# A change to a kernel

A Trainium2 kernel in Tile. Each change is traced through the code before it is run; then its result is given, and at the end why.

## The inputs

From the reference program:

~~~python
D_MODEL = 2048
BATCH = 1
SEQ = 256
DEPTH = 2
DEC_BATCH = 8
DEC_SEQ = 8
PAST_LEN = 2048
PAGE_SIZE = 128
GLA_HEADS = 4
GLA_KEY_DIM = D_MODEL // 2
GLA_VAL_DIM = D_MODEL
GLA_HEAD_K = GLA_KEY_DIM // GLA_HEADS
GLA_HEAD_V = GLA_VAL_DIM // GLA_HEADS
GLA_GATE_RANK = 16
GLA_GATE_TAU = 16.0
GLA_CHUNK = 64
GLA_IN_WIDTH = 2 * GLA_KEY_DIM + 2 * GLA_VAL_DIM + GLA_GATE_RANK
SG_WIDTH = D_MODEL
SG_GROUPS = 8
SG_GROUP_DIM = SG_WIDTH // SG_GROUPS
SG_CHUNK = 128
D_FF = 4 * D_MODEL
N_MIXERS = 2
N_GLA = (DEPTH + 1) // 2
N_SG = DEPTH // 2
DEEPNORM_ALPHA = (2.0 * DEPTH) ** 0.25
DEEPNORM_BETA = (8.0 * DEPTH) ** -0.25
LN_EPS = 1e-5
HEAD_NORM_EPS = 1e-6
kernel_name = "gla_gmlp_hybrid_deepnorm_step"
_drawn_inputs = setup_inputs
def setup_inputs(seed: int = 0) -> dict:
    key = jax.random.key(seed)
    ks = jax.random.split(key, 24)
    nrm = lambda k, shape, s: jax.random.normal(k, shape, jnp.float32) * s
    return {
        "x_prompt": nrm(ks[0], (BATCH, SEQ, D_MODEL), 1.0),
        "x_sample": nrm(ks[1], (DEC_BATCH, DEC_SEQ, D_MODEL), 1.0),
        "state_gla": nrm(ks[2], (N_GLA, DEC_BATCH, GLA_HEADS, GLA_HEAD_K, GLA_HEAD_V), 1.0),
        "gla_w_in": nrm(ks[3], (N_GLA, D_MODEL, GLA_IN_WIDTH), D_MODEL ** -0.5),
        "gla_w_gate": nrm(ks[4], (N_GLA, GLA_GATE_RANK, GLA_KEY_DIM), GLA_GATE_RANK ** -0.5),
        "gla_b_gate": nrm(ks[5], (N_GLA, GLA_KEY_DIM), 0.1),
        "gla_norm_g": 1.0 + nrm(ks[6], (N_GLA, GLA_HEADS, GLA_HEAD_V), 0.02),
        "gla_w_out": nrm(ks[7], (N_GLA, GLA_VAL_DIM, D_MODEL), GLA_VAL_DIM ** -0.5 * DEEPNORM_BETA),
        "sg_w_in": nrm(ks[8], (N_SG, D_MODEL, 2 * SG_WIDTH), D_MODEL ** -0.5),
        "sg_b_in": nrm(ks[9], (N_SG, 2 * SG_WIDTH), 0.02),
        "sg_v_norm_g": 1.0 + nrm(ks[10], (N_SG, SG_WIDTH), 0.02),
        "sg_v_norm_b": nrm(ks[11], (N_SG, SG_WIDTH), 0.02),
        "sg_w_spatial": nrm(ks[12], (N_SG, SG_GROUPS, SG_CHUNK, SG_CHUNK), SG_CHUNK ** -0.5),
        "sg_b_spatial": 1.0 + nrm(ks[13], (N_SG, SG_GROUPS, SG_CHUNK), 0.02),
        "sg_w_out": nrm(ks[14], (N_SG, SG_WIDTH, D_MODEL), SG_WIDTH ** -0.5 * DEEPNORM_BETA),
        "mlp_w1": nrm(ks[15], (DEPTH, D_MODEL, D_FF), D_MODEL ** -0.5),
        "mlp_w2": nrm(ks[16], (DEPTH, D_FF, D_MODEL), D_FF ** -0.5 * DEEPNORM_BETA),
        "ln1_g": 1.0 + nrm(ks[17], (DEPTH, D_MODEL), 0.02),
        "ln1_b": nrm(ks[18], (DEPTH, D_MODEL), 0.02),
        "ln2_g": 1.0 + nrm(ks[19], (DEPTH, D_MODEL), 0.02),
        "ln2_b": nrm(ks[20], (DEPTH, D_MODEL), 0.02),
    }
def setup_inputs(seed=0):
    import zlib
    import numpy as np
    out = dict(_drawn_inputs(seed))
    spreads = {}
    factors = {'gla_norm_g': 22.099, 'sg_v_norm_g': 8.079, 'sg_v_norm_b': 8.262, 'sg_b_spatial': 26.13}
    for name, (base, spread) in spreads.items():
        noise = np.random.default_rng([zlib.crc32(name.encode()), seed]).standard_normal(out[name].shape)
        drawn = base * np.exp(spread * noise) if base else spread * noise
        out[name] = __import__('jax').numpy.asarray(drawn.astype(out[name].dtype))
    for name, factor in factors.items():
        out[name] = (out[name] * factor).astype(out[name].dtype)
    return out
~~~

## The kernel

This version passes the check below.

~~~python
from contextlib import ExitStack
import concourse.bass as bass
import concourse.tile as tile
from concourse import mybir
from concourse._compat import with_exitstack
from concourse.masks import make_identity
F32 = mybir.dt.float32
F32R = mybir.dt.float32r
I32 = mybir.dt.int32
AF = mybir.ActivationFunctionType
ALU = mybir.AluOpType
AX = mybir.AxisListType
P = 128
D = 2048
KT = D // P
TP = 256
DB, DS = 8, 8
T = TP + DB * DS
TW = T + 2
H = 4
DK, DV = 256, 512
CH = 64
NCH = TP // CH
ALPHA = (2.0 * 2) ** 0.25
LN_EPS = 1e-5
HEAD_EPS = 1e-6
TAU = 16.0
UK = 4
UN = 256
NU = KT // UK
WARM = 9
LINE = 64
BIG = KT * T + LINE
V_BG, V_NG = 0, 8
V_L1G, V_L1B, V_L2G, V_L2B = 24, 56, 88, 120
V_SB, V_SG, V_SBB = 152, 184, 200
V_N = 216
class Ring:
    def __init__(self, pool, tag):
        self.pool, self.tag, self.gap = pool, tag, False
    def part(self, p, name):
        t = self.pool.tile([P, UK, UN], F32R, tag=p + self.tag, name=name)
        if not self.gap:
            self.pool.tile([P, LINE // 4], F32, tag="gap", name=name + "_gap", bufs=1)
            self.gap = True
        return t
class Side:
    def __init__(self, steps, units):
        self.steps, self.units = list(steps), units
    def __call__(self):
        n = -(-len(self.steps) // max(self.units, 1))
        self.units -= 1
        for _ in range(n):
            self.steps.pop(0)()
    def flush(self):
        while self.steps:
            self.steps.pop(0)()
@with_exitstack
def step_kernel(ctx: ExitStack, tc: tile.TileContext, A):
    nc = tc.nc
    uid = [0]
    def nm(s):
        uid[0] += 1
        return f"{s}_{uid[0]}"
    cp = ctx.enter_context(tc.tile_pool(name="cp", bufs=1))
    big = ctx.enter_context(tc.tile_pool(name="big", bufs=1))
    wraw = ctx.enter_context(tc.tile_pool(name="wraw", bufs=3))
    wa = ctx.enter_context(tc.tile_pool(name="wa", bufs=4))
    mm = ctx.enter_context(tc.tile_pool(name="mm", bufs=4, space=bass.MemoryType.PSUM))
    gls = ExitStack()
    gl = gls.enter_context(tc.tile_pool(name="gl", bufs=4, space=bass.MemoryType.PSUM))
    mx = None
    rings = [Ring(wa, "a")]
    turn = [0]
    banks = [0]
    units = [0]
    def mmtile(n=T):
        if mx is not None:
            banks[0] = (banks[0] + 1) % 6
        return (mx if banks[0] > 3 else mm).tile([P, n], F32, tag="mm", name=nm("mm"), padded_shape=[P, 512])
    def gltile(n=512):
        return gl.tile([P, n], F32, tag="gl", name=nm("gl"), padded_shape=[P, 512])
    vec = cp.tile([P, V_N], F32, tag="vec", name="vec")
    nc.gpsimd.dma_start(vec[:], A["vec"])
    ident = cp.tile([P, P], F32, tag="ident", name="ident")
    make_identity(nc, ident[:])
    ones = cp.tile([P, P], F32, tag="ones", name="ones")
    nc.vector.memset(ones[:], 1.0)
    ones_r = cp.tile([P, P], F32R, tag="ones_r", name="ones_r")
    nc.vector.memset(ones_r[:].bitcast(F32), 1.0)
    eps_l = cp.tile([P, 1], F32, tag="epsl", name="eps_l")
    nc.vector.memset(eps_l[:], LN_EPS)
    eps_h = cp.tile([P, 1], F32, tag="epsh", name="eps_h")
    nc.vector.memset(eps_h[:], HEAD_EPS)
    cp.tile([P, LINE - 8], F32, tag="fill", name="fill")
    def col(c):
        return vec[:, c : c + 1]
    def unit(w, row0, q, col0, ring):
        raw = wraw.tile([P, UK, UN], F32, tag="raw", name=nm("raw"))
        src = w[row0 // (UK * P) + q, col0 // UN]
        hi = ring.part("h", nm("wh"))
        lo = ring.part("l", nm("wl"))
        units[0] += 1
        step = 2 if units[0] <= 2 else UK
        for k in range(0, UK, step):
            nc.sync.dma_start(raw[:, k : k + step, :], src[:, k : k + step, :])
        step = 1 if units[0] == 1 else step
        for k in range(0, UK, step):
            ks = slice(k, k + step)
            if units[0] == 1:
                before_unit(k)
            nc.scalar.copy(hi[:, ks, :], raw[:, ks, :])
            nc.vector.tensor_sub(lo[:, ks, :], raw[:, ks, :], hi[:, ks, :].bitcast(F32))
        return hi, lo
    def warm_up():
        ps = gltile(P)
        for _ in range(WARM):
            nc.tensor.matmul(ps[:], ones[:], ones[:], start=True, stop=True)
    def next_ring():
        turn[0] += 1
        return rings[turn[0] % len(rings)]
    def mm3(ps, wh, wl, kk, n, rh, rl, k, c0, cn, first, last):
        s = slice(n * P, (n + 1) * P)
        x_h, x_l = rh[:, k, c0 : c0 + cn], rl[:, k, c0 : c0 + cn]
        nc.tensor.matmul(ps, wl[:, kk, s], x_h, start=first, stop=False)
        nc.tensor.matmul(ps, wh[:, kk, s], x_l, start=False, stop=False)
        nc.tensor.matmul(ps, wh[:, kk, s], x_h, start=False, stop=last)
    def group(w, row0, cols, rh, rl, evict, side=None, width=T, before=None):
        ps = [mmtile(width) for _ in range(2 * len(cols))]
        for q in range(NU):
            if before is not None:
                before(q)
            for i, c in enumerate(cols):
                wh, wl = unit(w, row0, q, c, next_ring())
                for n in range(2):
                    for kk in range(UK):
                        k = q * UK + kk
                        mm3(ps[2 * i + n][:], wh, wl, kk, n, rh, rl, k, 0, width, k == 0, k == KT - 1)
                if side is not None:
                    side()
        for n in range(2 * len(cols)):
            evict(n, ps[n])
    def rsqrt(out, src, scale, eps, eps_t, pool):
        w = pool.tile([P, T], F32, tag="nw", name=nm("nw"), bufs=1)
        y = pool.tile([P, T], F32, tag="ny", name=nm("ny"), bufs=1)
        nc.scalar.activation(y[:], src, AF.Abs_reciprocal_sqrt, bias=eps_t[:], scale=scale)
        nc.vector.tensor_scalar(w[:], src, -0.5 * scale, -0.5 * eps, op0=ALU.mult, op1=ALU.add)
        nc.vector.tensor_mul(w[:], w[:], y[:])
        nc.vector.tensor_mul(w[:], w[:], y[:])
        nc.vector.scalar_tensor_tensor(out, w[:], 1.5, y[:], op0=ALU.add, op1=ALU.mult)
    lp = l2 = z = None
    w_in = A["gla_w_in"]
    C_Q, C_K, C_V, C_R = 0, H * DK, 2 * H * DK, 2 * H * DK + H * DV
    def bigtile(tag, dt, name, width=T):
        t = (lp if tag == "b1" else big).tile([P, BIG], dt, tag=tag, name=nm(name))
        start = LINE // 2 if width == T else 0
        return t[:, start : start + KT * width].rearrange("p (k t) -> p k t", t=width)
    def parts(pair, name, width=T):
        return bigtile(pair + "0", F32R, name + "h", width), bigtile(pair + "1", F32R, name + "l", width)
    xh, xl = parts("a", "x")
    o_all = bigtile("b0", F32, "o_all")
    gst = ExitStack()
    gp = gst.enter_context(tc.tile_pool(name="gp", bufs=1))
    g2 = gst.enter_context(tc.tile_pool(name="g2", bufs=2))
    g3 = gst.enter_context(tc.tile_pool(name="g3", bufs=4))
    xT = A["xT"].rearrange("(k p) t -> p k t", p=P)
    def x_in(q):
        raws = []
        for k in range(4 * q, 4 * q + 4, 2):
            raw = g3.tile([P, 2, DV], F32, tag="st", name=nm("xr"))
            (nc.sync if q else nc.scalar).dma_start(raw[:, :, 0:T], xT[:, k : k + 2, :])
            raws.append(raw)
        return raws
    def x_parts(ks, xr):
        nc.scalar.copy(xh[:, ks, 0:T], xr)
        nc.vector.tensor_sub(xl[:, ks, 0:T], xr, xh[:, ks, 0:T].bitcast(F32))
    def load_x(q):
        for i, raw in enumerate(x_in(q)):
            x_parts(slice(4 * q + 2 * i, 4 * q + 2 * i + 2), raw[:, :, 0:T])
    first_x = x_in(0)
    def before_unit(k):
        x_parts(slice(k, k + 1), first_x[k // 2][:, k % 2 : k % 2 + 1, 0:T])
    smask = gp.tile([P, T], F32, tag="smask", name="smask")
    nc.vector.memset(smask[:], 1.0)
    nc.vector.memset(smask[:, 0:TP:CH], 0.0)
    nc.vector.memset(smask[:, TP:T:DS], 0.0)
    W0, W1 = TP, TP - P
    mf = gp.tile([P, DV], F32, tag="kip", name="mf")[:, 0 : W0 + W1]
    nc.gpsimd.memset(mf, 1.0)
    for c0, w in ((0, W0), (W0, W1)):
        nc.gpsimd.affine_select(out=mf[:, c0 : c0 + w], in_=mf[:, c0 : c0 + w], compare_op=ALU.is_ge, fill=0.0,
                                base=0, pattern=[[1, w]], channel_multiplier=-1)
    mask_p = gp.tile([P, W0 + W1], I32, tag="maskp", name="mask_p")
    nc.vector.tensor_copy(mask_p[:], mf)
    ms2 = []
    for c in range(2):
        m = gp.tile([P, 4, DS], F32, tag=f"ms{c}", name=f"ms{c}")
        nc.gpsimd.memset(m[:], 1.0)
        nc.gpsimd.affine_select(out=m[:], in_=m[:], compare_op=ALU.is_ge, fill=0.0, base=-DS * c,
                                pattern=[[-32, 4], [0, DS]], channel_multiplier=1)
        nc.gpsimd.affine_select(out=m[:], in_=m[:], compare_op=ALU.is_ge, fill=0.0, base=DS * c,
                                pattern=[[32, 4], [1, DS]], channel_multiplier=-1)
        ms2.append(m)
    nc.vector.tensor_add(ms2[0][:], ms2[0][:], ms2[1][:])
    mask_s = gp.tile([P, 4, DS], I32, tag="masks", name="mask_s")
    nc.vector.tensor_copy(mask_s[:], ms2[0][:])
    scp = gp.tile([P, W0 + W1], F32, tag="scp", name="scp")
    nc.gpsimd.memset(scp[:], 0.0)
    scs = gp.tile([P, 2, 32], F32, tag="scs", name="scs")
    nc.gpsimd.memset(scs[:], 0.0)
    scst = gp.tile([P, 2, P], F32R, tag="scst", name="scst")
    nc.gpsimd.memset(scst[:].bitcast(F32), 0.0)
    QW = P + DS
    qm = gp.tile([P, 2, DB * QW], F32R, tag="qm", name="qm")
    nc.gpsimd.memset(qm[:].bitcast(F32), 0.0)
    fac = gp.tile([P, 2, 9], F32, tag="fac", name="fac")
    nc.vector.memset(fac[:], 1.0)
    kz = gp.tile([P, 4, 2, 2, P], F32R, tag="kz", name="kz")
    nc.gpsimd.memset(kz[:].bitcast(F32), 0.0)
    glow = gp.tile([96, T], F32R, tag="glow", name="glow")
    wgr = gp.tile([P, 2, TP], F32, tag="sq", name="wgr")[:, 0, :].rearrange("p (k n) -> p k n", n=16)
    wg2 = gp.tile([96, H * DK], F32R, tag="wg2", name="wg2")
    def load_gates():
        nc.sync.dma_start(wgr, A["gla_w_low"])
        wgr2 = gp.tile([P, 4, DV], F32, tag="vtp", name="wgr2")[:].rearrange("p a b -> p (a b)")[:, 0 : H * DK]
        for i in range(6):
            nc.sync.dma_start(wgr2[16 * i : 16 * (i + 1), :], A["gla_w_gate"])
        nc.scalar.copy(wg2[:], wgr2[0:96])
        nc.vector.tensor_sub(wg2[64:96, :], wgr2[64:96], wg2[64:96, :].bitcast(F32))
    def low_gate():
        wgp = []
        for i in range(2):
            t = g3.tile([P, 2, DV], F32R, tag="st", name=nm("wgp"))
            v = t[:].rearrange("p a (b c) -> p (a b) c", c=P)
            nc.vector.memset(t[:].bitcast(F32), 0.0)
            ks = slice(8 * i, 8 * i + 8)
            v3 = v[:, :, 0:96].rearrange("p k (c h n) -> p k c h n", c=3, h=2)
            w3 = wgr[:, ks, :].unsqueeze(2).to_broadcast([P, 8, 3, 16])
            nc.scalar.copy(v3[:, :, :, 0, :], w3)
            nc.vector.tensor_sub(v3[:, :, :, 1, :], w3, v3[:, :, :, 0, :].bitcast(F32))
            wgp.append(v)
        ps = gltile(T)
        for k in range(KT):
            lhs = wgp[k // 8][:, k % 8, :]
            nc.tensor.matmul(ps[:], lhs, xl[:, k, 0:T], start=(k == 0), stop=False)
            nc.tensor.matmul(ps[:], lhs, xh[:, k, 0:T], start=False, stop=(k == KT - 1))
        nc.scalar.copy(glow[:], ps[0:96, :])
        nc.vector.tensor_sub(glow[32:64, :], ps[32:64, :], glow[32:64, :].bitcast(F32))
    S0 = A["state"]
    SO = A["o_state_s"]
    def bc4(ap):
        return ap.rearrange("p (b o t) -> p b o t", b=DB, o=1)
    def pairs(t):
        return t[:].rearrange("p (a v f) -> p a v f", a=2, v=2)
    def chunks(ap):
        return ap.rearrange("p (n w) -> p n w", w=CH)
    def gather(dst, blk, q, queue=nc.gpsimd):
        n = blk.shape[1] // P
        src = blk.rearrange("p (n q f) -> p n q f", q=4, f=32)
        out = dst.rearrange("p (n i f) -> p n i f", i=4, f=32)
        for i in range(4):
            queue.dma_start(out[32 * q : 32 * (q + 1), :, i, :], src[32 * i : 32 * (i + 1), :, q, :])
    class Head:
        def __init__(hd, h):
            hd.h = h
            hd.eb, hd.ei, hd.ee = {}, {}, {}
        def tiles(hd):
            hd.qd = gp.tile([P, 2, T], F32, tag="qd", name=nm("qd"))
            hd.qx = gp.tile([P, 2, 5 * CH], F32, tag="qx", name=nm("qx"))
            hd.kip = gp.tile([P, 2, TP], F32, tag="kip", name=nm("kip"))
            hd.kte = gp.tile([P, 2, T], F32, tag="kte", name=nm("kte"))
            hd.kis = gp.tile([P, 2, DB, 4, DS], F32, tag="kis", name=nm("kis"))
            hd.ktp = gp.tile([P, 2, 2, P], F32, tag="ktp", name=nm("ktp"))
            hd.va = gp.tile([P, 2, 2, 2, 2, P], F32, tag="vtp", name=nm("va"))
        def vt_prompt(hd, vt, blk):
            return hd.va[:, vt // 2, 0, vt % 2, blk, :]
        def v_prompt(hd, blk):
            return hd.va[:, :, 0, :, blk, :]
        def v_sample(hd, g):
            return hd.va[:, :, 1, :, g, :].bitcast(F32R)
        def gate_logits(hd):
            hd.dec = g2.tile([P, 2, NCH + DB], F32, tag="dec", name=nm("dec"))
            for kt in range(2):
                hd.eb[kt] = g2.tile([P, T], F32, tag="eb", name=nm("eb"))
                hd.ei[kt] = g2.tile([P, T], F32, tag="ei", name=nm("ei"))
                f = 2 * hd.h + kt
                ps = gltile(T)
                nc.tensor.matmul(ps[:], wg2[:, f * P : (f + 1) * P], glow[:], start=True, stop=True)
                nc.scalar.activation(hd.eb[kt][:], ps[:], AF.Abs, bias=col(V_BG + f))
                nc.vector.tensor_scalar(hd.ei[kt][:], ps[:], col(V_BG + f), 0.0, op0=ALU.add, op1=ALU.min)
            for kt in range(2):
                nc.scalar.activation(hd.eb[kt][:], hd.eb[kt][:], AF.Exp, scale=-1.0)
        def gate_sums(hd):
            for kt in range(2):
                b = g = hd.eb[kt]
                mn = hd.ei[kt]
                hd.ee[kt] = ee = g2.tile([P, T], F32, tag="ee", name=nm("ee"))
                nc.scalar.activation(g[:], g[:], AF.Ln, bias=1.0)
                nc.vector.tensor_sub(mn[:], mn[:], g[:])
                nc.vector.tensor_tensor_scan(b[:], smask[:], mn[:], 0.0, op0=ALU.mult, op1=ALU.add)
                for c0, n, w in ((0, NCH, CH), (TP, DB, DS)):
                    v = b[:, c0 : c0 + n * w].rearrange("p (n w) -> p n w", w=w)
                    nc.vector.tensor_sub(
                        ee[:, c0 : c0 + n * w].rearrange("p (n w) -> p n w", w=w),
                        v[:, :, w - 1 : w].to_broadcast([P, n, w]),
                        v,
                    )
        def gate_decays(hd):
            for kt in range(2):
                eb, ei, ee = hd.eb[kt], hd.ei[kt], hd.ee[kt]
                nc.scalar.activation(ei[:], eb[:], AF.Exp, scale=-1.0 / TAU)
                nc.scalar.activation(eb[:], eb[:], AF.Exp, scale=1.0 / TAU)
                nc.scalar.activation(ee[:], ee[:], AF.Exp, scale=1.0 / TAU)
                nc.vector.tensor_copy(hd.dec[:, kt, 0:NCH], eb[:, CH - 1 : TP : CH])
                nc.vector.tensor_copy(hd.dec[:, kt, NCH:], eb[:, TP + DS - 1 : T : DS])
            hd.factors()
        def factors(hd):
            d1, d2, d3 = (hd.dec[:, :, c : c + 1] for c in (1, 2, 3))
            nc.vector.tensor_copy(fac[:, :, 1:2], d1)
            nc.vector.tensor_mul(fac[:, :, 2:3], d1, d2)
            nc.vector.tensor_copy(fac[:, :, 4:5], d2)
            nc.vector.tensor_copy(fac[:, :, 7:8], d3)
            nc.vector.tensor_mul(fac[:, :, 6:7], d2, d3)
            nc.vector.tensor_mul(fac[:, :, 5:6], fac[:, :, 2:3], d3)
        def blocks(hd, pool, tag):
            return pool.tile([P, 4, TP], F32, tag=tag, name=nm("blk"))
        def ev_k(hd, kt, ps):
            ei, ee = hd.ei[kt], hd.ee[kt]
            kte = hd.kte[:, kt, :]
            nc.vector.tensor_mul(kte, ps[:], ee[:])
            nc.vector.tensor_mul(hd.kip[:, kt, :], ps[:, 0:TP], ei[:, 0:TP])
            nc.vector.tensor_mul(
                hd.kis[:, kt],
                bc4(ps[:, TP:T]).to_broadcast([P, DB, 4, DS]),
                bc4(ei[:, TP:T]).to_broadcast([P, DB, 4, DS]),
            )
            kend = g2.tile([P, TP], F32, tag="vfm", name=nm("kend"), bufs=1)
            nc.vector.tensor_mul(chunks(kend[:]), chunks(kte[:, 0:TP]),
                                 fac[:, kt, 5:9].unsqueeze(2).to_broadcast([P, NCH, CH]))
            kst = g2.tile([P, DB, 4, DS], F32, tag="vst", name=nm("kst"))
            two = [P, DB, 2, DS]
            hi = kst[:, :, 0:2, :]
            nc.scalar.copy(hi.bitcast(F32R), bc4(kte[:, TP:T]).to_broadcast(two))
            nc.vector.tensor_sub(kst[:, :, 2:4, :], bc4(kte[:, TP:T]).to_broadcast(two), hi)
            if kt == 0:
                hd.kb = hd.blocks(gp, "blk")
            nc.vector.transpose(hd.kb[:, kt, :], kend[:])
            nc.vector.transpose(hd.kb[:, 2 + kt, :], kst[:].rearrange("p b c t -> p (b c t)"))
            if kt == 1:
                for q in range(4):
                    hd.gather_kz(q)
        def gather_kz(hd, q):
            kb = hd.kb[:].rearrange("p a b -> p (a b)")
            gather(kz[:, q].bitcast(F32).rearrange("p k b f -> p (k b f)"), kb[:, 2 * TP :], q, nc.gpsimd)
        def gather_k(hd, q):
            kb = hd.kb[:].rearrange("p a b -> p (a b)")
            gather(hd.ktp[:].rearrange("p k b f -> p (k b f)"), kb[:, 0 : 2 * TP], q, nc.sync if hd.h == H - 1 else nc.gpsimd)
        def ev_q(hd, kt, ps):
            qd = hd.qd[:, kt, :]
            nc.vector.scalar_tensor_tensor(qd, ps[:], DK ** -0.5, hd.eb[kt][:], op0=ALU.mult, op1=ALU.mult)
            qx = chunks(hd.qx[:, kt, :])
            for c0, n in ((0, 3), (3, 2)):
                nc.vector.tensor_mul(qx[:, c0 : c0 + n, :], chunks(qd[:, (NCH - n) * CH : TP]),
                                     fac[:, kt, c0 : c0 + n].unsqueeze(2).to_broadcast([P, n, CH]))
            qs = qd[:, TP:T].rearrange("p (b t) -> p b t", t=DS)
            qv = qm[:, kt, :].rearrange("p (b w) -> p b w", w=QW)
            nc.scalar.copy(qv[:, :, 0:DS], qs)
            nc.vector.tensor_sub(qv[:, :, DB * DS : DB * DS + DS], qs, qv[:, :, 0:DS].bitcast(F32))
        def ev_v(hd, vt, ps):
            if vt % 2 == 0:
                hd.vb[vt // 2] = hd.blocks(*((g3, "st") if vt else (gp, "blk")))
            vb = hd.vb[vt // 2]
            nc.vector.transpose(vb[:, vt % 2, :], ps[:, 0:TP])
            vst = g2.tile([P, DB, 4, DS], F32, tag="vst", name=nm("vst"))
            two = [P, DB, 2, DS]
            hi = vst[:, :, 0::2, :]
            nc.scalar.copy(hi.bitcast(F32R), bc4(ps[:, TP:T]).to_broadcast(two))
            nc.vector.tensor_sub(vst[:, :, 1::2, :], bc4(ps[:, TP:T]).to_broadcast(two), hi)
            hd.vst.append(vst)
            if vt % 2:
                for v in range(2):
                    nc.vector.transpose(vb[:, 2 + v, :], hd.vst.pop(0)[:].rearrange("p b c t -> p (b c t)"))
        def gather_v(hd, i):
            for q in range(4):
                gather(hd.va[:, i].rearrange("p c v b f -> p (c v b f)"),
                          hd.vb[i][:].rearrange("p a b -> p (a b)"), q)
        def project_kq(hd, side):
            h = hd.h
            def ev(n, ps):
                if n == 0:
                    side.flush()
                (hd.ev_k if n < 2 else hd.ev_q)(n % 2, ps)
            group(w_in, 0, (C_K + h * DK, C_Q + h * DK), xh, xl, ev, side)
        def project_v(hd, side):
            c = C_V + hd.h * DV
            hd.vb, hd.vst = {}, []
            def ev(n, ps):
                if n == 2:
                    if hd.h:
                        side.flush()
                    hd.tiles()
                    hd.gather_v(0)
                hd.ev_v(n, ps)
                if n == 3:
                    hd.gather_v(1)
            if hd.h == 0:
                group(w_in, 0, (c, c + UN), xh, xl, ev, side)
            else:
                for v0 in (0, 2):
                    group(w_in, 0, (c + v0 * P,), xh, xl, lambda n, ps, v0=v0: ev(v0 + n, ps), side)
        def project_r(hd, side):
            hd.sr = []
            def ev(n, ps):
                sr = g2.tile([P, T], F32, tag="sr", name=nm("sr"), bufs=4)
                nc.scalar.activation(sr[:], ps[:], AF.Silu)
                hd.sr.append(sr)
            for v0 in (0, 2):
                group(w_in, 0, (C_R + hd.h * DV + v0 * P,), xh, xl, ev, side)
        def weigh(hd):
            for n in range(4):
                f = 4 * hd.h + n
                o = o_all[:, f, 0:T]
                nc.vector.scalar_tensor_tensor(o, o, col(V_NG + f), hd.sr[n][:], op0=ALU.mult, op1=ALU.mult)
        def finish(hd):
            for n in range(4):
                o = o_all[:, 4 * hd.h + n, 0:T]
                nc.vector.tensor_mul(o, o, hd.rs[:])
        def prompt_scores(hd):
            pc = gltile(W0 + W1)
            for kt in range(2):
                for c in range(NCH):
                    rows = slice((c % 2) * CH, (c % 2 + 1) * CH)
                    d0 = c * CH if c < 2 else W0 + (c - 2) * CH
                    nc.tensor.matmul(pc[rows, d0 : d0 + CH], hd.kip[:, kt, c * CH : (c + 1) * CH],
                                     hd.qd[:, kt, c * CH : (c + 1) * CH], start=(kt == 0 and c < 2),
                                     stop=(kt == 1 and c == NCH - 1))
                    if c < NCH - 1:
                        w = (NCH - 1 - c) * CH
                        rhs = hd.qd[:, kt, TP - CH : TP] if c == 2 else hd.qx[:, kt, 3 * CH * c : 3 * CH * c + w]
                        nc.tensor.matmul(pc[rows, d0 + CH : d0 + CH + w], hd.kte[:, kt, c * CH : (c + 1) * CH], rhs,
                                         start=False, stop=(kt == 1 and c == 2))
            for r0, a, b in ((0, 0, W0 + W1), (CH, CH, W0), (CH, W0 + CH, W0 + W1)):
                rows = slice(r0, r0 + CH)
                nc.vector.copy_predicated(scp[rows, a:b], mask_p[rows, a:b], pc[rows, a:b])
        def prompt_o(hd, i):
            h = hd.h
            if i == 0:
                hd.s1 = gp.tile([P, T], F32, tag="s1", name=nm("s1"))
            s1 = hd.s1
            po = gltile()
            pv = po[:].rearrange("p (v t) -> p v t", t=TP)
            for v in range(2):
                vt = 2 * i + v
                nc.tensor.matmul(pv[:, v, :], hd.vt_prompt(vt, 0), scp[:, 0:W0], start=(v == 0), stop=False)
                nc.tensor.matmul(pv[:, v, P:TP], hd.vt_prompt(vt, 1), scp[:, W0:], start=False, stop=(v == 1))
            nc.scalar.copy(o_all[:, 4 * h + 2 * i : 4 * h + 2 * i + 2, 0:TP], pv)
            sq = gp.tile([P, 2, TP], F32, tag="sq", name=nm("sq"))
            nc.scalar.activation(sq[:], pv, AF.Square)
            if i == 0:
                nc.vector.tensor_add(s1[:, 0:TP], sq[:, 0, :], sq[:, 1, :])
            else:
                for v in range(2):
                    nc.vector.tensor_add(s1[:, 0:TP], s1[:, 0:TP], sq[:, v, :])
        def prompt_state(hd, kt):
            if kt == 0:
                hd.S = g3.tile([P, 2, DV], F32, tag="st", name=nm("S"))
            pu = gltile()
            for blk in range(2):
                nc.tensor.matmul(pairs(pu), hd.ktp[:, kt, blk, :], hd.v_prompt(blk),
                                 start=(blk == 0), stop=(blk == 1))
            nc.scalar.copy(hd.S[:, kt, :], pu[:])
            if kt == 1:
                nc.gpsimd.dma_start(A["o_state_p"][hd.h].rearrange("(k p) v -> p k v", p=P), hd.S[:])
        def sample_scores(hd):
            hd.st = {}
            hd.load(0)
            hd.load(1)
            for g in range(2):
                pc = gltile(32)
                for kt in range(2):
                    ki = hd.kis[:, kt].rearrange("p b c t -> p (b c t)")
                    nc.tensor.matmul(pc[:], ki[:, g * P : (g + 1) * P],
                                     hd.qd[:, kt, TP + 32 * g : TP + 32 * (g + 1)], start=(kt == 0), stop=(kt == 1))
                nc.vector.copy_predicated(scs[:, g, :], mask_s[:].rearrange("p a b -> p (a b)"), pc[:])
                hi = scst[:, g, 32 * g : 32 * (g + 1)]
                nc.scalar.copy(hi, scs[:, g, :])
                nc.vector.tensor_sub(scst[:, g, 64 + 32 * g : 64 + 32 * (g + 1)], scs[:, g, :], hi.bitcast(F32))
        def load(hd, b):
            hd.st[b] = g3.tile([P, 2, DV], F32, tag="st", name=nm("st"))
            nc.sync.dma_start(hd.st[b][:], S0[b, hd.h].rearrange("(k p) v -> p k v", p=P))
        def sample_first(hd):
            hd.po = gltile()
            for g in range(2):
                nc.tensor.matmul(pairs(hd.po), scst[:, g, :], hd.v_sample(g), start=(g == 0), stop=False)
        def sample_step(hd, b, kt):
            g, i = b // 4, b % 4
            if kt == 0 and b + 2 < DB:
                hd.load(b + 2)
            st, po = hd.st[b], hd.po
            sth = g2.tile([P, DV], F32R, tag="sth", name=nm("sth"))
            stl = g2.tile([P, DV], F32R, tag="stl", name=nm("stl"))
            nc.scalar.copy(sth[:], st[:, kt, :])
            nc.vector.tensor_sub(stl[:], st[:, kt, :], sth[:].bitcast(F32))
            for part in (stl, sth):
                nc.tensor.matmul(po[:], qm[:, kt, b * P : (b + 1) * P], part[:], start=False,
                                 stop=(b == DB - 1 and kt == 1 and part is sth))
            pu = gltile()
            nc.tensor.matmul(pairs(pu), kz[:, i, kt, g, :], hd.v_sample(g), start=True, stop=True)
            nc.vector.scalar_tensor_tensor(st[:, kt, :], st[:, kt, :], hd.dec[:, kt, NCH + b : NCH + b + 1],
                                           pu[:], op0=ALU.mult, op1=ALU.add)
            if kt == 1:
                nc.gpsimd.dma_start(SO[b, hd.h].rearrange("(k p) v -> p k v", p=P), st[:])
        def sample_o(hd):
            h, s1 = hd.h, hd.s1
            os_ = gp.tile([P, DV], F32, tag="sq", name=nm("os"))
            nc.scalar.copy(os_[:], hd.po[:])
            pt = gltile()
            for vt in range(4):
                nc.tensor.transpose(pt[:, vt * P : (vt + 1) * P], os_[:, vt * P : (vt + 1) * P], ident[:])
            pv = pt[:].rearrange("p (v c t) -> p v c t", v=4, c=2)
            o_s = o_all[:, 4 * h : 4 * h + 4, TP:T]
            nc.scalar.copy(o_s, pv[:, :, 0, :])
            nc.vector.tensor_add(o_s, o_s, pv[:, :, 1, :])
            sq = g2.tile([P, 4, DB * DS], F32, tag="vfm", name=nm("sq"), bufs=1)
            nc.scalar.activation(sq[:], o_s, AF.Square)
            nc.vector.tensor_reduce(s1[:, TP:T], sq[:].rearrange("p v t -> p t v"), axis=AX.X, op=ALU.add)
            pr = gltile(T)
            nc.tensor.matmul(pr[:], ones[:], s1[:], start=True, stop=True)
            hd.rs = gp.tile([P, T], F32, tag="rs", name=nm("rs"))
            rsqrt(hd.rs[:], pr[:], 1.0 / DV, HEAD_EPS, eps_h, gp)
        def steps(hd):
            yield hd.sample_scores
            yield hd.prompt_scores
            yield hd.sample_first
            sample = [lambda b=b, kt=kt: hd.sample_step(b, kt) for b in range(DB) for kt in range(2)]
            prompt = {0: lambda: hd.prompt_o(0), 2: lambda: hd.prompt_o(1),
                      12: lambda: hd.prompt_state(0), 14: lambda: hd.prompt_state(1)}
            for i, x in enumerate(sample):
                if i in prompt:
                    yield prompt[i]
                yield (lambda x=x, q=i - 4: (hd.gather_k(q), x())) if 0 <= i - 4 < 4 else x
            yield hd.sample_o
            yield hd.weigh
            yield hd.finish
    hds = [Head(h) for h in range(H)]
    warm_up()
    for h, hd in enumerate(hds):
        gates = [hd.gate_logits, hd.gate_sums, hd.gate_decays]
        if h == 0:
            side = Side([lambda: None, lambda: load_x(1), lambda: None, lambda: load_x(2), lambda: load_gates(),
                         lambda: load_x(3), low_gate, *gates], 4 * NU)
            hd.project_v(side)
            hd.project_kq(side)
        else:
            hd.project_v(side)
            hd.project_kq(Side(gates, 2 * NU))
        side = Side(hd.steps(), 2 * NU + (2 * NU if h < H - 1 else 2))
        hd.project_r(side)
    oh, ol = parts("a", "o")
    def split_o(ks):
        for k in ks:
            nc.scalar.copy(oh[:, k, 0:T], o_all[:, k, 0:T])
            nc.vector.tensor_sub(ol[:, k, 0:T], o_all[:, k, 0:T], oh[:, k, 0:T].bitcast(F32))
    def second_half():
        nonlocal lp, l2, z, gl, mx
        side.flush()
        split_o(range(4 * (H - 1), 4 * H))
        gst.close()
        gls.close()
        gl = ctx.enter_context(tc.tile_pool(name="gs", bufs=2, space=bass.MemoryType.PSUM))
        mx = ctx.enter_context(tc.tile_pool(name="mx", bufs=2, space=bass.MemoryType.PSUM))
        banks[0] = 3
        lp = ctx.enter_context(tc.tile_pool(name="lp", bufs=1))
        l2 = ctx.enter_context(tc.tile_pool(name="l2", bufs=2))
        wb = ctx.enter_context(tc.tile_pool(name="wb", bufs=4))
        rings.append(Ring(wb, "b"))
        wb.tile([P, LINE // 4], F32, tag="fill", name="fill_b", bufs=1)
        z = lp.tile([P, KT, T], F32, tag="z", name="z")
        lp.tile([P, 3 * LINE // 4], F32, tag="fill", name="fill_l")
        for q in range(2):
            nc.gpsimd.dma_start(z[:, 8 * q : 8 * q + 8, :], xT[:, 8 * q : 8 * q + 8, :])
    class Norm:
        def __init__(self, src, vg, vb, raw=None, last=False):
            self.src, self.vg, self.vb, self.last = src, vg, vb, last
            self.A = lp.tile([P, T], F32, tag="stA", name=nm("stA"))
            self.Q = lp.tile([P, T], F32, tag="stQ", name=nm("stQ"))
            self.c = lp.tile([P, T], F32, tag="stc", name=nm("stc"))
            self.raw = None
            if raw is not None:
                self.raw = gh, gl_ = parts(raw, "dg", TW)
            if raw is not None and not last:
                for j, v in enumerate((vg, vb)):
                    one = slice(T + j, T + j + 1)
                    full = vec[:, v : v + KT].unsqueeze(2)
                    nc.scalar.copy(gh[:, :, one], full)
                    nc.vector.tensor_sub(gl_[:, :, one], full, gh[:, :, one].bitcast(F32))
        def square(self, j):
            s = l2.tile([P, T], F32, tag="s", name=nm("s"))
            nc.scalar.activation(s[:], self.src[:, j, 0:T], AF.Square)
            return s
        def total(self, x):
            hi = l2.tile([P, T], F32R, tag="r", name=nm("hi"))
            lo = l2.tile([P, T], F32R, tag="f", name=nm("lo"))
            nc.scalar.copy(hi[:], x)
            nc.vector.tensor_sub(lo[:], x, hi[:].bitcast(F32))
            p = gltile(T)
            nc.tensor.matmul(p[:], ones_r[:], lo[:], start=True, stop=False)
            nc.tensor.matmul(p[:], ones_r[:], hi[:], start=False, stop=not self.last)
            return p
        def take(self, j):
            A_, Q_, d = self.A[:], self.Q[:], self.src[:, j, 0:T]
            s = self.square(j) if j else None
            if j == 0:
                nc.scalar.copy(A_, d)
                nc.scalar.activation(Q_, d, AF.Square)
            elif j < KT - 2 or not self.last:
                nc.vector.tensor_add(A_, A_, d)
                nc.vector.tensor_add(Q_, Q_, s[:])
            if j == KT - (3 if self.last else 1):
                self.pA, self.pQ = self.total(A_), self.total(Q_)
            if j >= KT - 2 and self.last:
                nc.tensor.matmul(self.pA[:], ones[:], d, start=False, stop=(j == KT - 1))
                nc.tensor.matmul(self.pQ[:], ones[:], s[:], start=False, stop=(j == KT - 1))
            if self.raw is not None:
                gh, gl_ = self.raw[0][:, j, 0:T], self.raw[1][:, j, 0:T]
                g = 1.0 if self.last else col(self.vg + j)
                nc.scalar.activation(gh, d, AF.Identity, scale=g)
                nc.vector.scalar_tensor_tensor(gl_, d, g, gh.bitcast(F32), op0=ALU.mult, op1=ALU.subtract)
        def add(self, j):
            h_ = KT // 2
            if j == 0:
                return
            if j == 1:
                nc.vector.tensor_add(self.A[:], self.src[:, 0, 0:T], self.src[:, 1, 0:T])
            elif j < h_ - 1:
                nc.vector.tensor_add(self.A[:], self.A[:], self.src[:, j, 0:T])
            elif j >= h_:
                self.take(j)
            else:
                a = l2.tile([P, T], F32R, tag="r", name=nm("a"))
                nc.vector.tensor_add(a[:], self.A[:], self.src[:, j, 0:T])
                p = gltile(T)
                nc.tensor.matmul(p[:], ones_r[:], a[:], start=True, stop=True)
                nc.scalar.activation(self.c[:], p[:], AF.Copy, scale=1.0 / (h_ * P))
                for i in range(h_):
                    nc.vector.tensor_sub(self.src[:, i, 0:T], self.src[:, i, 0:T], self.c[:])
                    self.take(i)
        def close(self, between=lambda: None):
            m2 = l2.tile([P, T], F32, tag="m2", name=nm("m2"), bufs=1)
            self.nd = lp.tile([P, T], F32, tag="nd", name=nm("nd"))
            self.rstd = lp.tile([P, T], F32, tag="rstd", name=nm("rstd"))
            nc.scalar.activation(m2[:], self.pA[:], AF.Square, scale=1.0 / D)
            nc.scalar.activation(self.nd[:], self.pA[:], AF.Copy, scale=-1.0 / D)
            nc.vector.scalar_tensor_tensor(m2[:], self.pQ[:], 1.0 / D, m2[:], op0=ALU.mult, op1=ALU.subtract)
            between()
            rsqrt(self.rstd[:], m2[:], 1.0, LN_EPS, eps_l, l2)
        def apply(self, j, yh=None, yl=None):
            y = self.src[:, j, 0:T]
            t = l2.tile([P, T], F32, tag="t", name=nm("t"), bufs=3)
            nc.vector.tensor_add(t[:], self.nd[:], y)
            nc.vector.scalar_tensor_tensor(t[:], t[:], col(self.vg + j), self.rstd[:], op0=ALU.mult, op1=ALU.mult)
            if yh is not None:
                nc.scalar.activation(yh[:, j, 0:T], t[:], AF.Identity, bias=col(self.vb + j))
            nc.scalar.activation(y, t[:], AF.Identity, bias=col(self.vb + j))
            if yh is not None:
                nc.vector.tensor_sub(yl[:, j, 0:T], y, yh[:, j, 0:T].bitcast(F32))
        def correct(self, ps):
            wgb = l2.tile([P, 2], F32, tag="wgb", name=nm("wgb"), bufs=4)
            nc.scalar.copy(wgb[:], ps[:, T:TW])
            t = l2.tile([P, T], F32, tag="t", name=nm("t"), bufs=3)
            nc.vector.scalar_tensor_tensor(t[:], self.nd[:], wgb[:, 0:1], ps[:, 0:T], op0=ALU.mult, op1=ALU.add)
            nc.vector.tensor_mul(t[:], t[:], self.rstd[:])
            return t, wgb[:, 1:2]
    def gemm(w, row0, col0, rh, rl, evict, quad=False, side=None, before=None, before_last=None):
        i = 0
        while i < D // UN:
            n2 = 2 if quad and i == 0 else 1
            group(w, row0, [col0 + (i + m) * UN for m in range(n2)], rh, rl,
                  lambda n, ps, i=i: evict(2 * i + n, ps), side, before=before if i == 0 else before_last if i == D // UN - 1 else None)
            i += n2
    def gemm_of(norm, out, w, col0, evict_raw, evict):
        yh, yl = parts(out, "y")
        norm.close()
        side = Side([lambda j=j: norm.apply(j, yh, yl) for j in range(KT)], 3 * NU)
        group(w, 0, (col0, col0 + UN), *norm.raw, evict_raw, side, width=TW)
        side.flush()
        for i in range(2, D // UN):
            group(w, 0, (col0 + i * UN,), yh, yl, lambda n, ps, i=i: evict(2 * i + n, ps))
        return yh, yl
    def residual_gemm(w, rh, rl, row0, scale, vg, vb, raw, quad=False, side=None, before=None, last=False):
        norm = None
        def evict(j, ps):
            nonlocal norm
            if j == 0:
                norm = Norm(z, vg, vb, raw, last)
            zj = z[:, j, :]
            if j < KT // 2:
                nc.vector.scalar_tensor_tensor(zj, zj, scale, ps[:], op0=ALU.mult, op1=ALU.add)
            else:
                nc.vector.tensor_add(zj, zj, ps[:])
            norm.add(j)
            if j == KT // 2 - 1:
                for i in range(KT // 2, KT):
                    zi = z[:, i, :]
                    nc.vector.scalar_tensor_tensor(zi, zi, scale, norm.c[:], op0=ALU.mult, op1=ALU.subtract)
        gemm(w, row0, 0, rh, rl, evict, quad, side, before)
        return norm
    def mlp(i, norm, y_in, h_in, vg, vb, raw, last=False):
        w1, w2 = A["mlp_w1"][i], A["mlp_w2"][i]
        NC_ = 4
        for c in range(NC_):
            hs = []
            def sq_relu(j, x, r):
                if not hs:
                    hs.extend(parts(h_in, "h"))
                hh, hl = hs
                f = l2.tile([P, T], F32, tag="f", name=nm("f"))
                nc.vector.scalar_tensor_tensor(f[:], x, 0.0, r[:], op0=ALU.max, op1=ALU.mult)
                nc.scalar.copy(hh[:, j, 0:T], f[:])
                nc.vector.tensor_sub(hl[:, j, 0:T], f[:], hh[:, j, 0:T].bitcast(F32))
            def evict(j, ps):
                r = l2.tile([P, T], F32, tag="r", name=nm("r"))
                nc.scalar.activation(r[:], ps[:], AF.Relu)
                sq_relu(j, ps[:], r)
            def evict_raw(j, ps):
                t, wb_ = norm.correct(ps)
                r = l2.tile([P, T], F32, tag="r", name=nm("r"))
                nc.scalar.activation(r[:], t[:], AF.Relu, bias=wb_)
                sq_relu(j, r[:], r)
            if c == 0:
                yh, yl = gemm_of(norm, y_in, w1, 0, evict_raw, evict)
            else:
                gemm(w1, 0, c * D, yh, yl, evict)
            if c < NC_ - 1:
                def evz(j, ps, s=ALPHA if c == 0 else 1.0):
                    nc.vector.scalar_tensor_tensor(z[:, j, :], z[:, j, :], s, ps[:], op0=ALU.mult, op1=ALU.add)
                gemm(w2, c * D, 0, *hs, evz)
            else:
                return residual_gemm(w2, *hs, c * D, 1.0, vg, vb, raw, last=last)
    def before(q):
        if q == NU - 1:
            second_half()
        else:
            split_o(range(UK * q, UK * (q + 1)))
    norm = residual_gemm(A["gla_w_out"], oh, ol, 0, ALPHA, V_L1G, V_L1B, "b", quad=True,
                         side=side, before=before)
    norm = mlp(0, norm, "a", "b", V_L2G, V_L2B, "a")
    nv = v = wsT = bb = wss = u_st = vb = None
    def spatial():
        nonlocal wsT, bb, wss, u_st, vb
        bs = bigtile("a1", F32, "bsp", TW).rearrange("p k t -> p (k t)")
        wsT = bs[:, 0 : 8 * P].rearrange("p (g t) -> p g t", g=8)
        bb = bs[:, 8 * P : 16 * P].rearrange("p (g t) -> p g t", g=8)
        wss = bs[:, 16 * P : 20 * P].rearrange("p (g t) -> p g t", g=8)
        u_st = bs[:, 20 * P : 20 * P + 5 * T].rearrange("p (g t) -> p g t", g=5)
        vb = bs[:, 20 * P + 5 * T : 26 * P + 5 * T].rearrange("p (j t) -> p j t", j=2)
        nc.gpsimd.dma_start(wsT, A["sg_wT"])
        nc.gpsimd.affine_select(out=wsT, in_=wsT, compare_op=ALU.is_ge, fill=0.0, base=0,
                                pattern=[[0, 8], [1, P]], channel_multiplier=-1)
        nc.gpsimd.dma_start(bb, A["sg_bs"].partition_broadcast(P))
        nc.vector.memset(wss, 0.0)
        for b in range(DB):
            nc.gpsimd.dma_start(wss[DS * b : DS * (b + 1), :, DS * b : DS * (b + 1)],
                                A["sg_wT"][0:DS, :, 0:DS])
        nc.gpsimd.affine_select(out=wss, in_=wss, compare_op=ALU.is_ge, fill=0.0, base=0,
                                pattern=[[0, 8], [1, 64]], channel_multiplier=-1)
    def put_v(j, x, bias):
        nonlocal v, nv
        if j == 0:
            v = bigtile("a0", F32, "v")
            nv = Norm(v, V_SG, V_SBB)
        vj = v[:, j, 0:T]
        nc.scalar.activation(vj, x, AF.Gelu, bias=bias)
        if j >= KT // 2:
            nc.vector.tensor_sub(vj, vj, nv.c[:])
        nv.add(j)
        if j == 3:
            spatial()
    def ev_v_raw(j, ps):
        t, wb_ = norm.correct(ps)
        bias = l2.tile([P, 1], F32, tag="bias", name=nm("bias"))
        nc.vector.tensor_add(bias[:], wb_, col(V_SB + KT + j))
        put_v(j, t[:], bias[:])
    yh, yl = gemm_of(norm, "b", A["sg_w_in"], D, ev_v_raw, lambda j, ps: put_v(j, ps[:], col(V_SB + KT + j)))
    nv.close()
    oV = A["o_vT"].rearrange("(k p) t -> p k t", p=P)
    nc.vector.memset(vb[:, :, T:], 0.0)
    vts = {}
    MOVED = (2, 6, 10, 14)
    def mix2(j0):
        for j in range(j0, j0 + 2):
            nv.apply(j)
            if j0 in MOVED:
                nc.vector.transpose(vb[:, j - j0, 0:T], v[:, j, 0:T])
        nc.gpsimd.dma_start(oV[:, j0 : j0 + 2, :], v[:, j0 : j0 + 2, TP:T])
        vts[j0] = l2.tile([P, 6, P], F32, tag="vt", name=nm("vt"))
        if j0 in MOVED:
            for q in range(4):
                gather(vts[j0][:].rearrange("p n f -> p (n f)"), vb.rearrange("p j t -> p (j t)"), q)
    def by_pe(j):
        pt = gltile(3 * P)
        nc.vector.memset(pt[64:P, 2 * P :], 0.0)
        for i in range(3):
            c = slice(i * P, min((i + 1) * P, T))
            nc.tensor.transpose(pt[0 : c.stop - c.start, i * P : (i + 1) * P], v[:, j, c], ident[:])
        nc.scalar.copy(vts[j - j % 2][:, 3 * (j % 2) : 3 * (j % 2) + 3, :], pt[:].rearrange("p (b f) -> p b f", f=P))
    def mix(j):
        g = j // 2
        if j - j % 2 not in MOVED:
            by_pe(j)
        vt = vts[j // 2 * 2][:, 3 * (j % 2) : 3 * (j % 2) + 3, :]
        pm = gltile(T)
        for blk in range(2):
            nc.tensor.matmul(pm[:, blk * P : (blk + 1) * P], vt[:, blk, :], wsT[:, g, :], start=True, stop=True)
        nc.tensor.matmul(pm[:, TP:T], vt[:, 2, :], wss[:, g, :], start=True, stop=True)
        return pm, g
    def mixed(j, pm, g):
        for blk in range(2):
            nc.vector.tensor_add(v[:, j, blk * P : (blk + 1) * P], pm[:, blk * P : (blk + 1) * P], bb[:, g, :])
        nc.vector.tensor_add(
            v[:, j, TP:T].rearrange("p (b t) -> p b t", t=DS),
            pm[:, TP:T].rearrange("p (b t) -> p b t", t=DS),
            bb[:, g : g + 1, 0:DS].to_broadcast([P, DB, DS]),
        )
    def ev_u(j, ps):
        u = u_st[:, j % 5, :]
        nc.scalar.activation(u, ps[:], AF.Gelu, bias=col(V_SB + j))
        nc.vector.tensor_mul(v[:, j, 0:T], v[:, j, 0:T], u)
    steps = []
    for step in "n0 n2 m0 m1 n4 n6 m2 m3 m4 m5 n8 n10 m6 m7 m8 m9 n12 n14 m10 m11 m12 m13 m14 m15".split():
        j = int(step[1:])
        steps.append((lambda j=j: mix2(j)) if step[0] == "n" else lambda j=j: mixed(j, *mix(j)))
    side = Side(steps, 6 * NU)
    ph, pl = yh, yl
    def split_p(ks):
        for k in ks:
            nc.scalar.copy(ph[:, k, 0:T], v[:, k, 0:T])
            nc.vector.tensor_sub(pl[:, k, 0:T], v[:, k, 0:T], ph[:, k, 0:T].bitcast(F32))
    def before_last(q):
        if q:
            split_p(range(UK * (q - 1), UK * q))
    gemm(A["sg_w_in"], 0, 0, yh, yl, ev_u, side=side, before_last=before_last)
    split_p(range(UK * (NU - 1), KT))
    norm = residual_gemm(A["sg_w_out"], ph, pl, 0, ALPHA, V_L1G + KT, V_L1B + KT, "a", quad=True)
    norm = mlp(1, norm, "b", "a", V_L2G + KT, V_L2B + KT, "b", last=True)
    on_pool = (5, 9)
    dh, dl = norm.raw
    ps = {}
    t_pool = l2.tile([P, T], F32, tag="s", name="t_pool")
    ident_r = l2.tile([P, P], F32R, tag="s", name="ident_r")
    nc.gpsimd.tensor_copy(ident_r[:], ident[:])
    def put_d(j):
        ps[j] = mmtile()
        nc.tensor.matmul(ps[j][:], ident_r[:], dl[:, j, 0:T], start=True, stop=False)
        nc.tensor.matmul(ps[j][:], ident_r[:], dh[:, j, 0:T], start=False, stop=False)
    on_pe = [j for j in range(KT) if j not in on_pool]
    nh = l2.tile([P, T], F32R, tag="r", name="nh")
    nl = l2.tile([P, T], F32R, tag="f", name="nl")
    def split_mean():
        nc.scalar.copy(nh[:], norm.nd[:])
        nc.vector.tensor_sub(nl[:], norm.nd[:], nh[:].bitcast(F32))
    norm.close(split_mean)
    for j in on_pe[:6]:
        put_d(j)
    oT = A["o_yT"].rearrange("(k p) t -> p k t", p=P)
    m_pool = l2.tile([P, T], F32, tag="vt", name="m_pool")
    nc.gpsimd.tensor_mul(m_pool[:], norm.nd[:], norm.rstd[:])
    for j in range(KT):
        y, g, b = z[:, j, :], col(norm.vg + j), col(norm.vb + j)
        if j in on_pool:
            nc.gpsimd.tensor_mul(t_pool[:], y, norm.rstd[:])
            nc.gpsimd.tensor_add(t_pool[:], t_pool[:], m_pool[:])
            nc.gpsimd.tensor_scalar(y, t_pool[:], g, b, op0=ALU.mult, op1=ALU.add)
        else:
            if j not in ps:
                put_d(j)
            t = l2.tile([P, T], F32, tag="t", name=nm("t"), bufs=3)
            nc.tensor.matmul(ps[j][:], ident_r[:], nl[:], start=False, stop=False)
            nc.tensor.matmul(ps[j][:], ident_r[:], nh[:], start=False, stop=True)
            nc.vector.scalar_tensor_tensor(t[:], ps[j][:], g, norm.rstd[:], op0=ALU.mult, op1=ALU.mult)
            nc.scalar.activation(y, t[:], AF.Identity, bias=b)
        if j < 2:
            nc.sync.dma_start(oT[:, j, :], z[:, j, :])
        elif j % 2 == 1:
            nc.sync.dma_start(oT[:, j - 1 : j + 1, :], z[:, j - 1 : j + 1, :])
def kernel(**inputs):
    import numpy as np
    import concourse.bacc as _bacc
    import concourse.tile as _tile
    from concourse.bass_utils import run_bass_kernel_spmd as _run
    I = {k: np.asarray(v) for k, v in inputs.items()}
    def cols(*vs):
        return np.concatenate([v.reshape(-1, P) for v in vs], axis=0)
    vec = cols(I["gla_b_gate"][0], I["gla_norm_g"][0], I["ln1_g"], I["ln1_b"], I["ln2_g"], I["ln2_b"],
               I["sg_b_in"][0], I["sg_v_norm_g"][0], I["sg_v_norm_b"][0])
    x = np.concatenate([I["x_prompt"].reshape(TP, D), I["x_sample"].reshape(DB * DS, D)], axis=0)
    def by_units(w):
        *n, r, c = w.shape
        w = w.reshape(*n, r // (UK * P), UK, P, c // UN, UN)
        i = len(n)
        return w.transpose(*range(i), i, i + 3, i + 2, i + 1, i + 4)
    w_in, n_in = I["gla_w_in"][0], I["gla_w_in"].shape[2] - I["gla_w_gate"].shape[1]
    arrays = {
        "vec": vec.T,
        "xT": x.T,
        "state": I["state_gla"][0],
        "gla_w_in": by_units(w_in[:, :n_in]),
        "gla_w_low": w_in[:, n_in:].reshape(KT, P, -1).transpose(1, 0, 2),
        "gla_w_gate": I["gla_w_gate"][0],
        "gla_w_out": by_units(I["gla_w_out"][0]),
        "sg_w_in": by_units(I["sg_w_in"][0]),
        "sg_wT": I["sg_w_spatial"][0].transpose(2, 0, 1),
        "sg_bs": I["sg_b_spatial"][0],
        "sg_w_out": by_units(I["sg_w_out"][0]),
        "mlp_w1": by_units(I["mlp_w1"]),
        "mlp_w2": by_units(I["mlp_w2"]),
    }
    arrays = {k: np.ascontiguousarray(a) for k, a in arrays.items()}
    outs = {
        "o_yT": (D, T),
        "o_state_p": (H, DK, DV),
        "o_state_s": (DB, H, DK, DV),
        "o_vT": (D, DB * DS),
    }
    nc = _bacc.Bacc("TRN2", target_bir_lowering=False, num_devices=1)
    A = {k: nc.dram_tensor(k, a.shape, F32, kind="ExternalInput").ap() for k, a in arrays.items()}
    A.update({k: nc.dram_tensor(k, s, F32, kind="ExternalOutput").ap() for k, s in outs.items()})
    with _tile.TileContext(nc, schedule_with_timeline_sim=True) as tc:
        step_kernel(tc, A)
    r = _run(nc, [arrays], core_ids=[0]).results[0]
    y = np.asarray(r["o_yT"]).T
    return (
        np.ascontiguousarray(y[:TP]).reshape(1, TP, D),
        np.ascontiguousarray(y[TP:]).reshape(DB, DS, D),
        np.asarray(r["o_state_p"]).reshape(1, 1, H, DK, DV),
        np.asarray(r["o_state_s"]).reshape(1, DB, H, DK, DV),
        np.ascontiguousarray(np.asarray(r["o_vT"]).T).reshape(1, DB, DS, D),
    )
~~~

## The check

Each version is built for the chip and then run in the instruction-level simulator with its race detector on. The run must end, and the outputs must be finite and agree with the reference within bounds. A version can fail by a data race, a semaphore race, a deadlock, NaN or inf, wrong values, a read of memory that it has not written, or a refusal by the build. The simulator fills memory that was never written with NaN and refuses most reads of bytes that still belong to an earlier tile. Tile gives a tile its slot at its first write; tiles of one tag take their slots in the order in which the code first writes them, while other ready work may be reordered; a deadlock over slots is found when the kernel is built.

## Change 1, to the kernel above

~~~diff
--- before.py
+++ after.py
@@ -786,7 +786,7 @@
     oV = A["o_vT"].rearrange("(k p) t -> p k t", p=P)
     nc.vector.memset(vb[:, :, T:], 0.0)
     vts = {}
-    MOVED = (2, 6, 10, 14)
+    MOVED = (2, 6, 8, 12, 14)
     def mix2(j0):
         for j in range(j0, j0 + 2):
             nv.apply(j)
@@ -827,7 +827,7 @@
         nc.scalar.activation(u, ps[:], AF.Gelu, bias=col(V_SB + j))
         nc.vector.tensor_mul(v[:, j, 0:T], v[:, j, 0:T], u)
     steps = []
-    for step in "n0 n2 m0 m1 n4 n6 m2 m3 m4 m5 n8 n10 m6 m7 m8 m9 n12 n14 m10 m11 m12 m13 m14 m15".split():
+    for step in "n0 n2 m0 m1 n4 n6 m2 m3 m4 m5 n8 m6 m7 n10 n12 m8 m9 m10 m11 n14 m12 m13 m14 m15".split():
         j = int(step[1:])
         steps.append((lambda j=j: mix2(j)) if step[0] == "n" else lambda j=j: mixed(j, *mix(j)))
     side = Side(steps, 6 * NU)
~~~

### Trace

1. Hunk 1: `MOVED` goes from (2, 6, 10, 14) to (2, 6, 8, 12, 14). Pairs 8 and 12 now go through `nc.vector.transpose` into `vb` and `gather` DMAs into tag "vt" (pool `l2`, 2 slots). Pair 10 now goes through `by_pe` (a `gl` PSUM tile, then `nc.scalar.copy` into "vt"). Hunk 2: `step` order from n8 on becomes n8 m6 m7 n10 n12 m8 m9 m10 m11 n14 m12 m13 m14 m15. Touched: tag "vt", `vb`, `gl` banks, and the pacing of `Side` against `ev_u`.

2. Are all steps still present? The n steps are 0, 2, 4, 6, 8, 10, 12, 14 (8) and the m steps are 0 to 15 (16), 24 in all. `Side(steps, 6 * NU)` has 24 units, so each call pops one. `gemm` makes 8 groups of 4 calls, 32; in the last 8 calls `len(self.steps)` is 0, so n = 0 and nothing is popped.

3. Does `ev_u(j)` ever multiply `v[:, j]` before `mixed(j)` has written it? Group i evicts u for j = 2i, 2i+1 after step 4(i+1).
   Group 0: n0 n2 m0 m1, evicts 0, 1.
   Group 1: n4 n6 m2 m3, evicts 2, 3.
   Group 2: m4 m5 n8 m6, evicts 4, 5.
   Group 3: m7 n10 n12 m8, evicts 6, 7; m7 is just in time.
   Group 4: m9 m10 m11 n14, evicts 8, 9.
   Group 5: m12 to m15, evicts 10, 11.
   Groups 6 and 7 find everything mixed. The multiplication always follows the mix in program order, and `v` accesses are ordered by Tile's dependencies.

4. Does any m precede its n? m6, m7 follow n6; m8, m9 follow n8; m10, m11 follow n10; m12, m13 follow n12; m14, m15 follow n14. `vts` is keyed by j0 with `j - j % 2` and `j // 2 * 2`, so the names exist.

5. Can two "vt" slots deadlock? The slot is taken at first write: in n for a moved pair, in the even m for a PE pair. First writes in code order: 2 (n2), 0 (m0), 6 (n6), 4 (m4), 8 (n8), 12 (n12), 10 (m10), 14 (n14).
   Tiles 2 and 0 fill both slots. n6 needs 0 freed: its last read is in m1, before n6. m4 needs 2 freed: m3, earlier. n8 needs 4 freed: m5, earlier. n12 needs 6 freed: m7, which the new order places before n12. m10 needs 8 freed: m9, earlier. n14 needs 10 or 12 freed: 10 ends in m11, earlier.
   Every wait points backwards. The moved m6 m7 are what closes n12; left after n12, its gather would have waited on a later read.

6. Is `vb` safe when moved pairs come close, 6 then 8, and 12 then 14? `nc.vector.transpose(vb[:, j - j0, 0:T], ...)` for n8 overwrites what the n6 gather DMAs read. Tile tracks that write-after-read and makes VectorE wait on the DMA completions. For its slot the n6 gather waits for tile 0's release at m1, and the n8 gather for m5, both earlier than the next transposes. So the wait neither races nor cycles; it costs time only.

7. Is all of tile 8 and 12 written? `gather` uses n = 768 // 128 = 6, q over 4 and i over 4, covering 128 partitions by 6 blocks by 128. `vb` columns T: are zeroed once by the memset and the transposes touch only 0:T, so columns 320 to 383 stay zero. `vb` lies at 4160 to 4928 of `bs`, beyond `u_st` (2560 to 4160) and inside 16·322 = 5152.

8. Is tile 10 complete through `by_pe`? For j = 10 and 11, `pt[64:P, 2 * P :]` is zeroed, three transposes fill the rest, and the copy writes slots 0:3 and 3:6. m10 reads 0:3 before j = 11 writes 3:6; those are disjoint. The source `v[:, j, c]` was applied in n10 and is unmixed until `mixed(j)`, which comes after the transposes.

9. PSUM: each PE mix takes `pt` then `pm` from two `gl` banks, with `pt` read by the copy and `pm` by `mixed` in the same step. At most two are live; a next `pt` waits on an earlier step's reads. The start=True matmuls into `pm` accumulate nothing, so a cleared bank bit loses no sum; the Trainium skill's PSUM page says `first_mm` clears bits, not data.

10. Is `o_vT` still the unmixed value? Its DMA is emitted in `mix2`, before `mixed` writes `v`, and the write-after-read is tracked. All eight pairs are sent.

11. Weighing: the riskiest new access is the n12 gather into the slot of tile 6, closed by m6 m7 standing before n12 in the new string; next is `vb` reuse from 6 to 8, closed by tracked dependencies. No fault was found, so the forecast is a pass.

Verdict before the run: it passes the check (chance of passing: 94 in 100).

### Result

The version passed the check.

## Why change 1 passed

A near version deadlocked:

~~~text
DeadlockException: Deadlock detected!
Tile dgh_2376_17530 (needed by I-17532, InstTensorCopy from kernel.py::595) is waiting for a slot of tag 'a0' of pool 'big' (bufs=1); all of that tag's slots are held by v_2059_14991.
Tile vt_2220_16150 (needed by I-16244, InstTensorCopy from kernel.py::806) is waiting for a slot of tag 'vt' of pool 'l2' (bufs=2); all of that tag's slots are held by vt_2202_16002, vt_2226_16192.
Tile wh_2362_17408 (needed by I-17411, InstTensorCopy from kernel.py::112) is waiting for a slot of tag 'hb' of pool 'wb' (bufs=4); all of that tag's slots are held by wh_2334_17128, wh_2340_17204, wh_2350_17288, wh_2356_17348.
[cut]
~~~

From that version to this one:

~~~diff
--- before.py
+++ after.py
@@ -787,5 +787,5 @@
     nc.vector.memset(vb[:, :, T:], 0.0)
     vts = {}
-    MOVED = (2, 6, 8, 10, 12, 14)
+    MOVED = (2, 6, 8, 12, 14)
     def mix2(j0):
         for j in range(j0, j0 + 2):
@@ -828,5 +828,5 @@
         nc.vector.tensor_mul(v[:, j, 0:T], v[:, j, 0:T], u)
     steps = []
-    for step in "n0 n2 m0 m1 n4 n6 m4 m5 m2 m3 n8 m6 m7 n10 m8 m9 n12 m10 m11 n14 m12 m13 m14 m15".split():
+    for step in "n0 n2 m0 m1 n4 n6 m2 m3 m4 m5 n8 m6 m7 n10 n12 m8 m9 m10 m11 n14 m12 m13 m14 m15".split():
         j = int(step[1:])
         steps.append((lambda j=j: mix2(j)) if step[0] == "n" else lambda j=j: mixed(j, *mix(j)))
~~~

The version holds because each first write to a "vt" tile (pool `l2`, 2 slots) comes after the last read of the tile whose slot it takes. First writes run 2, 0, 6, 4, 8, 12, 10, 14: `m4` needs tile 2, whose last read is in `m3`. In the new string `m2 m3` stands before `m4 m5`.

The near version had `n6 m4 m5 m2 m3`. Its message names vt_2220 waiting at a copy while vt_2202 and vt_2226 hold both slots. Counting the `nm` calls between them fits tiles 4, 2 and 6: 18 from 2202 to 2220, 6 from 2220 to 2226. So `by_pe(4)`'s copy waited for tile 2, while tile 2's readers, `m2` and `m3`, came later in code.

They likely could not go ahead because `m2`'s `pm` must follow `m4`'s `pm` in the first-write order of tag "gl", and the matmul that first writes `m4`'s `pm` reads what that copy writes. `m4`'s `pt` alone would not block them, since it holds one of that tag's two slots. The other differences, pair 10 leaving `MOVED` and the order after `m7`, touch none of tiles 2, 4 and 6. The waits on 'a0' and 'hb' are likely downstream. The rule comes from the stated slot order and the message; no skill page is needed. The build stopped, so that version gave no program.

On a chip. No chip run of this version is shown, and a pass in the simulator leaves that open.

The trace in hindsight. Step 5 decided it: "m4 needs 2 freed: m3, earlier" is the wait that closed the wrong way in the near version, and the whole slot list recounts correctly. One sentence in it is false: "The moved m6 m7 are what closes n12; left after n12". The old string also had `m6 m7` before `n12`; they moved only ahead of `n10`. Step 11 keeps n12 as the riskiest place, while the near run broke at tile 4. Step 3's "just in time" overstates `m7`: it is the first of the four steps of group 3, while `m1` and `m3` come last in their groups. The pass settles, for the simulator, the `vb` reuse of step 6 and the place of `m7` in step 3.

To carry over. When a step list is reordered over a two-slot tag, write the tiles in first-write order and check that each one's evicted tile has its last read earlier in the list, including tiles first written inside a later mix step.
